# A change to a kernel

A Trainium2 kernel in raw Bass. Each change is traced through the code before it is run; then its result is given, and at the end why.

## The inputs

From the reference program:

~~~python
D_MODEL = 1024
BATCH = 1
SEQ = 1024
DEPTH = 1
DEC_BATCH = 8
DEC_SEQ = 8
PAST_LEN = 8192
PAGE_SIZE = 128
H_A = 4
DK_A = 128
DV_A = 128
CONV_A = 4
CHUNK_A = 64
H_B = 4
DH_B = 128
H_IDX = 8
D_IDX = 64
TOPK_MAX = 256
Q_BLOCK = 128
N_BUCKETS = 32
MAX_DIST = 2048
D_FF = 2816
CONV_F = 3
EPS = 1e-6
QKV_A = H_A * (2 * DK_A + DV_A)
IN_SIZES = (QKV_A, H_A, H_A, H_A * DV_A, 3 * H_B * DH_B, H_IDX * D_IDX, D_IDX, H_IDX, D_MODEL, D_MODEL)
IN_TOTAL = sum(IN_SIZES)
kernel_name = 'hybrid_deltanet_dsa_convffn_step'
_drawn_inputs = setup_inputs
def setup_inputs(seed: int = 0) -> dict:
    key = jax.random.key(seed)
    ks = jax.random.split(key, 32)
    f32 = jnp.float32
    n_pages = PAST_LEN // PAGE_SIZE
    n_used = DEC_BATCH * n_pages
    n_pool = n_used + n_used // 4
    def nrm(k, shape, scale):
        return jax.random.normal(k, shape, f32) * scale
    page_table = jax.random.permutation(ks[0], n_pool)[:n_used].reshape(DEC_BATCH, n_pages).astype(jnp.int32)
    dt = jnp.exp(jax.random.uniform(ks[13], (DEPTH, H_A), f32, math.log(1e-3), math.log(1e-1)))
    return {
        'x_prompt': nrm(ks[1], (BATCH, SEQ, D_MODEL), 1.0),
        'x_sample': nrm(ks[2], (DEC_BATCH, DEC_SEQ, D_MODEL), 1.0),
        'cache_k': nrm(ks[3], (DEPTH, n_pool, PAGE_SIZE, H_B, DH_B), 1.0),
        'cache_v': nrm(ks[4], (DEPTH, n_pool, PAGE_SIZE, H_B, DH_B), 1.0),
        'cache_idx_k': nrm(ks[5], (DEPTH, n_pool, PAGE_SIZE, D_IDX), 1.0),
        'state_a_conv': nrm(ks[6], (DEPTH, DEC_BATCH, CONV_A - 1, QKV_A), 1.0),
        'state_a_rec': nrm(ks[7], (DEPTH, DEC_BATCH, H_A, DK_A, DV_A), 0.1),
        'state_ffn_conv': nrm(ks[8], (DEPTH, DEC_BATCH, CONV_F - 1, 2 * D_FF), 1.0),
        'page_table': page_table,
        'w_in': nrm(ks[9], (DEPTH, D_MODEL, IN_TOTAL), D_MODEL ** -0.5),
        'conv_a_w': nrm(ks[10], (DEPTH, CONV_A, QKV_A), CONV_A ** -0.5),
        'a_log': jnp.log(jax.random.uniform(ks[11], (DEPTH, H_A), f32, 1.0, 16.0)),
        'dt_bias': dt + jnp.log(-jnp.expm1(-dt)),
        'norm_a_g': 1.0 + nrm(ks[12], (DEPTH, DV_A), 0.02),
        'w_proj_a': nrm(ks[14], (DEPTH, H_A * DV_A, D_MODEL), (H_A * DV_A) ** -0.5),
        'w_proj_b': nrm(ks[15], (DEPTH, H_B * DH_B, D_MODEL), (H_B * DH_B) ** -0.5),
        'w_out': nrm(ks[16], (DEPTH, D_MODEL, D_MODEL), D_MODEL ** -0.5),
        'rel_bias': nrm(ks[17], (N_BUCKETS, H_B), 0.5),
        'norm1_g': 1.0 + nrm(ks[18], (DEPTH, D_MODEL), 0.02),
        'norm2_g': 1.0 + nrm(ks[19], (DEPTH, D_MODEL), 0.02),
        'w_up': nrm(ks[20], (DEPTH, D_MODEL, 2 * D_FF), D_MODEL ** -0.5),
        'conv_f_w': nrm(ks[21], (DEPTH, CONV_F, 2 * D_FF), CONV_F ** -0.5),
        'conv_f_b': nrm(ks[22], (DEPTH, 2 * D_FF), 0.02),
        'w_down': nrm(ks[23], (DEPTH, D_FF, D_MODEL), D_FF ** -0.5),
        'final_g': 1.0 + nrm(ks[24], (D_MODEL,), 0.02),
    }
def setup_inputs(seed=0):
    import zlib
    import numpy as np
    out = dict(_drawn_inputs(seed))
    spreads = {}
    factors = {'norm_a_g': 8.0, 'norm2_g': 2.807, 'conv_f_b': 4.082, 'final_g': 8.119, 'rel_bias': 3.41}
    for name, (base, spread) in spreads.items():
        noise = np.random.default_rng([zlib.crc32(name.encode()), seed]).standard_normal(out[name].shape)
        drawn = base * np.exp(spread * noise) if base else spread * noise
        out[name] = __import__('jax').numpy.asarray(drawn.astype(out[name].dtype))
    for name, factor in factors.items():
        out[name] = (out[name] * factor).astype(out[name].dtype)
    return out
~~~

## The kernel

This version passes the check below. Parts that the changes do not touch are left out, as marked.

~~~python
from contextlib import ExitStack
import numpy as np
import concourse.bass as bass
from concourse import mybir
F32 = mybir.dt.float32
F32R = mybir.dt.float32r
BF16 = mybir.dt.bfloat16
I32 = mybir.dt.int32
U32 = mybir.dt.uint32
ALU = mybir.AluOpType
ACT = mybir.ActivationFunctionType
AX = mybir.AxisListType
P = 128
DM, SEQ, DEC_B, DEC_T = 1024, 1024, 8, 8
NS = DEC_B * DEC_T
T = SEQ + NS
KD = DM // P
H, DH = 4, 128
HI, DI = 8, 64
PAST, PAGE = 8192, 128
N_PAGES = PAST // PAGE
TOPK = 256
NT = SEQ // P
FF = 2816
FC = FF // P
EPS = 1e-6
N_BUCKETS, MAX_DIST = 32, 2048
CK_ROWS = 640 * PAGE
CI_ROWS = 640 * 8
ARENA = 53000
NEG, MARK = -1e30, -3e38
FAR = 1e6
TOKENS = [(0, 512), (512, 512), (1024, NS)]
A_CH = 3 * H
PR_Z, PR_Q, PR_K, PR_GA, PR_GB, PR_N = 12, 16, 20, 24, 32, 40
REV = SEQ + P
VEC = {}
def _vec_columns():
    at = 0
# ... lines 40 to 45 left out
CONSTS = ["IDN", "ONES", "UP", "UPS", "ST", "STS", "BLK", "CAU", "NEW", "L0", "L1", "L2", "L3", "L4", "L5", "L6",
          "THR", "BEQ", "IOT"]
C_AT = {n: i * P for i, n in enumerate(CONSTS)}
N_CONST = len(CONSTS) * P
# ... lines 50 to 70 left out
    for lev in range(7):
# ... lines 72 to 88 left out
    const = np.concatenate([np.asarray(c[n], np.float32) for n in CONSTS], axis=1)
# ... lines 90 to 97 left out
def program(nc, a, o, s):
    with ExitStack() as ctx:
        def sb(name, n, dt=F32, parts=P):
            return ctx.enter_context(nc.sbuf_tensor(name, [parts, n], dt))
        def lasting(name):
            return ctx.enter_context(nc.semaphore(name))
        phase = []
        def sem(name):
            phase.append(nc.alloc_semaphore(name))
            return phase[-1]
# ... lines 108 to 116 left out
        rest = early.enter_context(nc.sbuf_tensor("rest", [P, ARENA - BASE], F32))
        psum = ctx.enter_context(nc.psum_tensor("psum", [P, 4096], F32))
        def at(off, n, dt=F32):
            assert off + n <= BASE or off >= BASE, (off, n)
            v = base[:, off:off + n] if off < BASE else rest[:, off - BASE:off - BASE + n]
            return v if dt == F32 else v.bitcast(dt)
        PP = [psum[:, 0:1536], psum[:, 1536:3072]]
        BK = [psum[:, k * 512:(k + 1) * 512] for k in range(8)]
        top = [0]
        def take(n):
            top[0] += n
            return top[0] - n
        const = at(take(N_CONST), N_CONST)
        vec = at(take(N_VEC), N_VEC)
        def C(name, rows=P, cols=P):
            return const[0:rows, C_AT[name]:C_AT[name] + cols]
        def V(name, k=0, n=1):
            return vec[:, VEC[name] + k:VEC[name] + k + n]
        def column(k, rows=P):
            return const[0:rows, C_AT["THR"] + k:C_AT["THR"] + k + 1]
        eps, qpos, newat, parity = column(64), column(65, NS), column(66, NS), column(67)
# ... lines 138 to 144 left out
        idx_cache = at(take(P), P, I32)
        new_sel = at(take(DEC_T), DEC_T)
        dist_t = at(take(P), P)
        lgs = at(take(512), 512)
        work = top[0]
        assert work + KD * T == BASE
        XN = at(take(KD * T), KD * T).rearrange("p (k t) -> p k t", t=T)
# ... lines 152 to 155 left out
        WB = [at(w, 4096).rearrange("p (k n) -> p k n", n=512) for w in (wb, wb2)]
# ... lines 157 to 159 left out
        STG = [at(stg + b * T, T) for b in range(4)]
        VST = [at(take(512), 512) for b in range(2)]
        z = take(KD * T)
        X = at(z, KD * T).rearrange("p (k t) -> p k t", t=T)
# ... lines 164 to 191 left out
        KG = [at(z + 4096, 4096).rearrange("p (n d) -> p n d", d=512), at(kg2, 4096).rearrange("p (n d) -> p n d", d=512)]
        QBC = [at(pg + b * 2048, 2048) for b in range(2)]
        QKS = at(take(512), 512).rearrange("p (c t) -> p c t", t=NS)
        ISC = [at(take(8), 8, I32) for b in range(2)]
        PDM = at(take(4), 4)
        LG8 = at(take(32), 32)
        assert top[0] <= ARENA, top[0]
        own_a, own_v, own_g, s_const = lasting("own_act"), lasting("own_dve"), lasting("own_pool"), lasting("consts_in")
        s_wix, s_x = sem("idx_weights_in"), sems("x_in", 4)
        s_sq, s_sqmm, s_std, s_xn = sem("squares"), sem("squares_summed"), sem("deviation"), sem("normed")
        s_full, s_free = sems("pp_full", 2), sems("pp_free", 2)
# ... lines 203 to 205 left out
        s_pt, s_pix, s_pg = sem("page_table_in"), sem("page_rows"), sems("pages_in", 4)
        s_ktp, s_kte, s_dot, s_dotp = sem("kt_psum"), sems("kt_out", 2), sems("dots_done", 2), sems("dots_psum", 2)
        s_rle, s_cmb, s_sce = sems("relu_out", 2), sems("combined", 2), sem("scores_out")
        s_nk, s_nke = sem("new_scores_psum"), sem("new_scores_out")
        s_load, _, s_sto = sems("weights_in", 2), None, sems("stored", 4)
        s_vps, s_vst, s_vo = sem("v_psum"), sems("v_staged", 2), sems("v_stored", 2)
        s_qks, s_qkp, s_qke, s_qso = sem("qk_sample_in"), sem("qk_sample_psum"), sem("qk_sample_out"), sem("qk_sample_stored")
        s_ptr, s_lists, s_ltp, s_idx = sem("page_rows_in"), sem("lists"), sem("lists_psum"), sem("indices")
        s_lg, s_rpe, s_rpu = sem("prompt_dots"), sems("prompt_relu", 2), sems("prompt_relu_used", 2)
        s_kgi, s_kgm, s_kgu = sems("keys_in", 2), sems("keys_times_queries", 2), sems("keys_summed", 2)
# ... lines 216 to 224 stand in the diff
                self.eng, self.s, self.n = eng, s, n
# ... lines 226 to 229 left out
            def settle(self):
                self.eng.wait_ge(self.s, self.n)
        def gather_rows(pool, own, ring, cache, s_in, s_u, isc, pdm, beside=None, then=None):
            own(pool.memset(pdm, 0.0))
            for b in range(2):
                own(pool.memset(ring[b], 0.0))
            n0 = own.n
# ... lines 237 to 265 stand in the diff
        with nc.Block() as block:
            @block.sync
            def _(sp):
                for q in range(4):
                    sp.dma_start(X[:, 2 * q:2 * q + 2, :], a["X"][:, 2 * q:2 * q + 2, :]).then_inc(s_x[q], 16)
                sp.dma_start(WIX, a["WIX"]).then_inc(s_wix, 16)
                sp.dma_start(WSM, a["WSM"]).then_inc(s_wix, 16)
                sp.dma_start(WB[0], a["WG"][0]).then_inc(s_load[0], 16)
# ... lines 274 to 316 left out
            def _(pool):
# ... lines 318 to 320 left out
                for j in range(8):
                    for g in range(4):
# ... lines 323 to 325 left out
                        pool.indirect_dma_start(
                            out=PG[g].rearrange("p o n -> p (o n)"), out_offset=None, in_=a["CI"],
# ... lines 328 to 340 stand in the diff
                pe.wait_ge(s_const, 32)
                uses = [0, 0]
                def project(b, K, weights, rhs, used=None):
                    n = uses[b] if used is None else used
                    if used is not None or n:
                        pe.wait_ge(s_free[b], n)
# ... lines 347 to 362 left out
                for t in range(NT + 2):
                    t0, n = (t * P, P) if t < NT else (SEQ, NS) if t == NT else (T - P, P)
# ... lines 365 to 432 left out
                for b in range(2):
                    pe.wait_ge(s_vst[b], 5 - b)
# ... lines 435 to 450 stand in the diff
                        r = slice(DI * (h % 2), DI * (h % 2) + DI)
                        if u >= 2:
                            pe.wait_ge(s_rpe[u % 2], u // 2)
                        for k0 in range(0, L, 512):
                            n = min(512, L - k0)
                            last = pe.matmul(psum[:, 1024 * (u % 2) + k0:1024 * (u % 2) + k0 + n],
                                             QI[r, h // 2, i * P:(i + 1) * P], KI[r, k0:k0 + n], start=True, stop=True)
# ... lines 458 to 473 stand in the diff
                own = Own(act, own_a)
                act.dma_start(const, a["CONST"]).then_inc(s_const, 16)
                act.dma_start(vec, a["VEC"]).then_inc(s_const, 16)
                for k in range(KD):
# ... lines 478 to 480 left out
                    act.activation(STG[k % 2], X[:, k, :], ACT.Square).then_inc(s_sq, 1)
# ... lines 482 to 500 left out
                with act.Fori(0, N_A // 2) as i:
                    for b in range(2):
                        for c in range(4):
                            act.wait_ge(s_sto[c], i * 32 + 16 * b)
                            act.wait_ge(s_full[c % 2], i * 4 + (U0 + 2 * b + c // 2 + 1))
                            act.activation(STG[c], PP[c % 2][:, 0:T], ACT.Copy).then_inc(s_free[c % 2], 1)
# ... lines 507 to 512 left out
                for b in range(2):
# ... lines 514 to 520 stand in the diff
                        if u >= 2:
                            act.wait_ge(s_rpu[u % 2], u // 2)
                        act.wait_ge(s_lg, u + 1)
                        act.activation(RP[u % 2][:, 0:L], psum[:, 1024 * (u % 2):1024 * (u % 2) + L], ACT.Relu,
                                       scale=wabs[:, i, h:h + 1]).then_inc(s_rpe[u % 2], 1)
# ... lines 526 to 534 stand in the diff
                        act.wait_ge(s_kgm[b], kg // 2 + 1)
# ... lines 536 to 540 left out
                        last.then_inc(s_kgu[b], 1)
# ... lines 542 to 544 left out
            def _(dve):
# ... lines 546 to 614 left out
                n0 = own.n
# ... lines 616 to 633 left out
                own(dve.tensor_copy(L["BV"][lo, :], L["LV"][up, ::-1]))
# ... lines 635 to 641 left out
                own(dve.tensor_tensor(L["LT1"][lo, :], L["LI"][lo, :], L["BI"][lo, :], ALU.subtract))
# ... lines 643 to 645 left out
                own(dve.tensor_tensor(L["LT1"][lo, :], L["LT1"][lo, :], L["LA"][lo, :], ALU.mult))
# ... lines 647 to 649 left out
                own(dve.tensor_scalar(L["KNEW"][lo, :], L["KEY"][lo, :], float(PAST), None, ALU.is_ge))
                own(dve.tensor_copy(KINT[lo, :], L["KEY"][lo, :]))
# ... lines 652 to 657 stand in the diff
# ... lines 658 to 662 left out
                n0 = own.n
                with dve.Fori(0, N_PAGES // 2) as r:
                    own.n = r * 4 + n0
                    for k in range(2):
                        dve.wait_ge(own_v, r * 4 + (n0 - 1 + k))
                        own(dve.tensor_scalar(L["LT2" if k else "LT1"][lo, :], L["KPG"][lo, :], C("IOT", NS)[:, bass.ds(r * 2 + k, 1)],
# ... lines 669 to 677 stand in the diff
                own(dve.tensor_scalar(L["LT2"][lo, :], L["KEY"][lo, :], newat, float(-PAST), ALU.subtract, ALU.add))
                own.settle()
                own(dve.scalar_tensor_tensor(out=L["LT1"][lo, :], in0=L["KNEW"][lo, :], scalar=FAR, in1=L["LT1"][lo, :], op0=ALU.mult, op1=ALU.add))
                dve.tensor_scalar(L["LT3"][lo, :], L["LT3"][lo, :], qpos, None, ALU.add).then_inc(s_lists, 1)
                for k0 in (0, 4):
                    own(dve.tensor_tensor(EQ4, L["LT2"][lo, :].unsqueeze(1).to_broadcast([NS, 4, TOPK]),
                                          C("THR", NS)[:, N_BUCKETS + k0:N_BUCKETS + k0 + 4].unsqueeze(2).to_broadcast([NS, 4, TOPK]), ALU.is_equal))
# ... lines 685 to 692 left out
                for i in range(2, NT):
# ... lines 694 to 705 left out
                    D = WK[i % 2][:, P * i:P * (i + 1)]
# ... lines 707 to 710 left out
                    n0 = own.n
# ... lines 712 to 714 left out
                        own(dve.tensor_scalar(DMY[:, 2 * k:2 * k + 2], C("ONES")[:, 0:2], 1.0, None, ALU.mult))
# ... lines 716 to 722 left out
                    own.n = n0 + TOPK
                    own.settle()
                    for k, (m8, W) in enumerate(pair):
# ... lines 726 to 742 stand in the diff
        OB = at(work + H * T, H * T).rearrange("p (h t) -> p h t", t=T)
        top[0] = work + 2 * H * T
        work2 = top[0]
        QKV = at(take(A_CH * T), A_CH * T).rearrange("p (c t) -> p c t", t=T)
# ... lines 747 to 752 stand in the diff
        CI = [at(take(CW), CW) for _ in range(3)]
        CV = [at(take(SEQ), SEQ) for _ in range(3)]
        SQ = [at(take(T), T) for _ in range(2)]
        NR = [at(take(T), T) for _ in range(2)]
        RT = [at(take(T), T) for _ in range(2)]
        RN = [c[:, 0:T] for c in CI]
        SIN = at(take(A_CH * NS), A_CH * NS).rearrange("p (c t) -> p c t", t=NS)
        SAS = at(take(A_CH * 3 * DEC_B), A_CH * 3 * DEC_B).rearrange("p (c t) -> p c t", t=3 * DEC_B)
        CIS = at(take(A_CH * NSC), A_CH * NSC).rearrange("p (c b t) -> p c b t", c=A_CH, b=DEC_B)
# ... lines 762 to 766 left out
        BUFS = ["KC", "VC", "R", "D", "GM", "ATT", "BM", "BL0", "BL1", "TI", "UI", "YS", "KBG", "KDC", "VB", "NW", "QD", "VN"]
        TILE = [{n: take(HD) for n in BUFS} for _ in range(2)]
        TILE.append(TILE[0])
# ... lines 770 to 781 stand in the diff
        s_gexp, s_gabs, s_gate, s_s0 = sem("decay_rate"), sem("gate_abs"), sem("gates"), sem("sample_state_in")
# ... lines 783 to 796 left out
        def await_stage(eng, x, who, stage, i=0):
# ... lines 798 to 820 left out
        s_rec, s_z, s_zs = sem("states_stored"), sems("z_in", 2), sems("z_silu", 2)
        s_osq, s_onp, s_one = sems("out_squares", 2), sems("out_norm_psum", 2), sems("out_norm", 2)
        s_on = sems("out_normed", 2)
        with nc.Block() as block:
            @block.sync
            def _(sp):
                sp.dma_start(SIN, s["PR"][0:A_CH, :, SEQ:T].rearrange("c p t -> p c t")).then_inc(s_si, 16)
                sp.dma_start(SAS, a["SA"]).then_inc(s_si, 16)
                with sp.Fori(0, 4) as i:
                    for b in range(3):
                        chunk = bass.ds(i * 2 + b, 1) if b < 2 else bass.ds(i + 8, 1)
                        sp.wait_ge(s_cv[b], i)
                        sp.dma_start(CI[b][:, 3:CW], s["PR"][chunk, :, :].rearrange("o p n -> p (o n)")).then_inc(s_ci[b], 16)
# ... lines 834 to 842 left out
                for h in range(H):
                    if h >= 2:
                        sp.wait_ge(s_on[h % 2], h // 2)
                    sp.dma_start(NR[h % 2], s["PR"][PR_Z + h]).then_inc(s_z[h % 2], 16)
                sp.wait_ge(s_rec, 32)
            @block.gpsimd
            def _(pool):
                own = Own(pool, own_g, counts["pool"])
# ... lines 851 to 859 left out
                with pool.Fori(0, NT // 2) as i:
# ... lines 861 to 863 left out
                    for x in range(2):
# ... lines 865 to 869 left out
# ... lines 870 to 880 stand in the diff
                with pe.Fori(0, 4) as i:
# ... lines 882 to 1050 left out
                for h in range(H):
                    b = h % 2
                    pe.wait_ge(s_osq[b], h // 2 + 1)
                    if h >= 2:
                        pe.wait_ge(s_ort[b], h // 2)
                    for t0, n in TOKENS:
                        last = pe.matmul(PP[b][:, t0:t0 + n], C("ONES"), SQ[b][:, t0:t0 + n], start=True, stop=True)
                    last.then_inc(s_onp[b], 1)
            @block.scalar
            def _(act):
                own = Own(act, own_a, counts["act"])
                act.activation(EXPA, V("alog", 0, H), ACT.Exp).then_inc(s_gexp, 1)
# ... lines 1063 to 1066 left out
                act.activation(GT1, GT1, ACT.Ln, bias=C("ONES")[:, 0:1]).then_inc(s_gexp, 1)
                counts["act"] = own.n
                act.wait_ge(s_cvs, 1)
                act.activation(QKV[:, :, SEQ:T], CVS.rearrange("p c b t -> p c (b t)"), ACT.Silu).then_inc(s_cvsa, 1)
# ... lines 1071 to 1155 left out
                for h in range(H):
                    b = h % 2
                    if h >= 2:
                        act.wait_ge(s_onp[b], h // 2)
                    act.activation(SQ[b], OA[:, h, :], ACT.Square).then_inc(s_osq[b], 1)
                    act.wait_ge(s_z[b], 16 * (h // 2 + 1))
                    act.activation(NR[b], NR[b], ACT.Silu).then_inc(s_zs[b], 1)
                    if h >= 2:
                        act.wait_ge(s_on[b], h // 2)
                    act.wait_ge(s_onp[b], h // 2 + 1)
                    act.activation(RT[b], PP[b][:, 0:T], ACT.Ln, scale=1.0 / DH, bias=eps).then_inc(s_ort[b], 1)
                    act.wait_ge(s_ort[b], h // 2 + 1)
                    act.activation(RN[b], RT[b], ACT.Exp, scale=-0.5).then_inc(s_one[b], 1)
            @block.vector
            def _(dve):
                own = Own(dve, own_v, counts["dve"])
                own(dve.tensor_tensor(G, smw[:, 0:NT + 1, 12:16], V("dtb", 0, H).unsqueeze(1).to_broadcast([P, NT + 1, H]), ALU.add))
# ... lines 1173 to 1180 left out
                own(dve.tensor_tensor(G, G, GT1, ALU.add))
# ... lines 1182 to 1187 stand in the diff
                own.settle()
                own(dve.tensor_copy(COAS[:, :, 3:27].rearrange("p c (b t) -> p c b t", t=3), CIS[:, :, :, 8:11]))
                taps = V("wa", 0, 4 * A_CH).rearrange("p (c j) -> p c j", j=4)
# ... lines 1191 to 1203 left out
                n0 = own.n
# ... lines 1205 to 1275 left out
                def values(x, i):
                    n, mat, tok, feat, bank, pm, pt, pf = shapes(x)
                    await_stage(dve, x, "pe", "vt", i)
                    done(x, "dve", dve.tensor_tensor(tok["VB"], pt[3], over_dims(SMALL[x]["GB"][0:n, H:2 * H], n), ALU.mult))
                def doubling(x, i, lev):
                    n, mat, tok, feat, bank, pm, pt, pf = shapes(x)
                    await_stage(dve, x, "pe", f"tu{lev}", i)
                    if lev < LEV[x]:
                        done(x, "dve", dve.tensor_tensor(mat["TI"], mat["TI"], pm[1], ALU.subtract))
                    done(x, "dve", dve.tensor_tensor(mat["UI"], mat["UI"], pm[2], ALU.subtract))
# ... lines 1286 to 1319 left out
                first_inverse(x, 0)
# ... lines 1321 to 1328 stand in the diff
                        if b >= 2:
                            dve.wait_ge(s_sps, b - 1)
                        dve.tensor_scalar(KDM[b % 2][0:NS, :], at(TILE[x]["KDC"], HD)[0:NS, :], C("BEQ", NS)[:, b:b + 1], None,
# ... lines 1332 to 1336 left out
                        dve.tensor_tensor(S0[:, k, :, :], S0[:, k, :, :], BK[4 + k % 2].rearrange("p (h e) -> p h e", h=H), ALU.add).then_inc(s_sns, 1)
                for h in range(H):
                    b = h % 2
                    dve.wait_ge(s_zs[b], h // 2 + 1)
                    own(dve.scalar_tensor_tensor(out=OA[:, h, :], in0=OA[:, h, :], scalar=V("gn"), in1=NR[b], op0=ALU.mult, op1=ALU.mult))
# ... lines 1342 to 1347 stand in the diff
        end_phase()
        top[0] = work2
        QF = at(take(H * T), H * T).rearrange("p (h t) -> p h t", h=H)
        KF = at(take(H * T), H * T).rearrange("p (h t) -> p h t", h=H)
# ... lines 1352 to 1359 stand in the diff
# ... lines 1360 to 1365 left out
        SRW = TOPK + DEC_T
# ... lines 1367 to 1373 stand in the diff
        BNR = at(take(H * DEC_T), H * DEC_T)[lo, :].rearrange("p (h t) -> p h t", h=H)
        DQ = at(take(DEC_T), DEC_T)[lo, :]
# ... lines 1376 to 1390 stand in the diff
                sp.dma_start(HOT[0:N_BUCKETS, :], a["HOT"]).then_inc(s_rel, 16)
# ... lines 1392 to 1406 stand in the diff
            @block.gpsimd
# ... lines 1408 to 1412 left out
            def _(pe):
# ... lines 1414 to 1422 left out
                pe.wait_ge(s_toc, H)
# ... lines 1424 to 1430 stand in the diff
                        last = pe.transpose(psum[0:NS, 2048 + h * TOPK + f * P:2048 + h * TOPK + (f + 1) * P], by_head[:, f, h, :], ident)
                last.then_inc(s_srp, 1)
                pe.wait_ge(s_sp, 1)
# ... lines 1434 to 1492 left out
            def _(act):
# ... lines 1494 to 1505 left out
                for u in range(NU + 2):
# ... lines 1507 to 1512 left out
                    if 1 <= u <= NU:
# ... lines 1514 to 1518 left out
                        act.activation(PTB[v % 2].rearrange("p k n -> p (k n)")[:, 0:L], psum[:, 2048:2048 + L], ACT.Copy).then_inc(s_tc, 1)
# ... lines 1520 to 1523 left out
                        act.activation(OB[:, h, i * P:(i + 1) * P], BK[6][:, 0:P], ACT.Copy).then_inc(s_oc, 1)
# ... lines 1525 to 1554 stand in the diff
                                      blk.unsqueeze(1).to_broadcast([NS, H, DEC_B, DEC_T]), ALU.mult))
                own(dve.tensor_scalar(DQ, C("THR", NS)[:, N_BUCKETS:N_BUCKETS + DEC_T], -1.0, qpos, ALU.mult, ALU.add))
# ... lines 1557 to 1577 left out
                dve.tensor_tensor(SR, SR, SM4[:, 0:H].unsqueeze(2).to_broadcast([NS, H, SRW]), ALU.subtract).then_inc(s_sx, 1)
                dve.wait_ge(s_se, 1)
# ... lines 1580 to 1583 left out
                own(dve.tensor_tensor(SR, SR, SM4[:, H:2 * H].unsqueeze(2).to_broadcast([NS, H, SRW]), ALU.mult))
# ... lines 1585 to 1591 stand in the diff
                    own(dve.reciprocal(RS[:, 2 * b + 1:2 * b + 2], RS[:, 2 * b:2 * b + 1]))
                    own.settle()
                    dve.tensor_scalar(LG[b][:, 0:L], LG[b][:, 0:L], RS[:, 2 * b + 1:2 * b + 2], None, ALU.mult).then_inc(s_pn, 1)
                dve.wait_ge(s_bt, 48)
# ... lines 1596 to 1634 left out
            def take(self, n):
                self.at += n
                assert self.at <= self.n, (self.at, self.n)
                return self.all[:, self.at - n:self.at]
# ... lines 1639 to 1645 left out
        with ExitStack() as stage:
# ... lines 1647 to 1656 left out
            with nc.Block() as block:
# ... lines 1658 to 1676 left out
                def _(pe):
                    uses = [0, 0]
# ... lines 1679 to 1881 left out
                            dve.tensor_scalar(STEP[:, 0:4], C("ONES")[:, 0:4], 1.0, None, ALU.mult).then_inc(own_v, 1)
# ... lines 1883 to 2042 left out
    const, comb, onehot = shape_constants()
# ... lines 2044 to 2104 left out
~~~

## The check

Each version is built for the chip and then run in the instruction-level simulator with its race detector on. The run must end, and the outputs must be finite and agree with the reference within bounds. A version can fail by a data race, a semaphore race, a deadlock, NaN or inf, wrong values, a read of memory that it has not written, or a refusal by the build. The simulator fills memory that was never written with NaN and refuses most reads of bytes that still belong to an earlier tile. The race detector takes semaphore waits and drains, with what follows from them, as order. Queue order serves between TensorE's matmuls and transposes, except in the row-tile case below; on another engine it does not order a compute instruction's write after an earlier compute instruction's read, whatever the distance. It also counts as data races, when nothing orders them, two engines on one PSUM bank and 32-partition quadrant, reads included; two matmuls from different row tiles of one tiling mode into one bank and quadrant; and two Pool instructions in which different Q7 cores both read or both write the same 16 partitions, the cores being counted from each operand's start partition. A wait on an engine's compute instruction covers its earlier compute instructions. Most reads of SBUF or PSUM bytes last written under another tensor's name are refused, padding included.

## Change 1, to the kernel above

~~~diff
--- before.py
+++ after.py
@@ -216,9 +216,9 @@
         s_qbc = sems("queries_in", 2)
         N_A = 6
         s_gp, s_gat = sem("gates_psum"), sem("gates_out")
-        K_POOL = 8
-        BESIDE = {3: "gkgg", 5: "kgkggkg", 7: "kgkgkgkgggggg"}
-        assert "".join(BESIDE.values()).count("g") == 16 and "".join(BESIDE.values()).count("k") == K_POOL
+        GATES_FIRST = 4
+        BESIDE = {3: "kgkg", 5: "kgkgkgkgkk", 7: "kgkgkgkgkkggkk"}
+        assert "".join(BESIDE.values()).count("g") == 16 - GATES_FIRST and "".join(BESIDE.values()).count("k") == 16
         U0 = 3
         class Own:
             def __init__(self, eng, s, n=0):
@@ -237,29 +237,22 @@
             def carry(k):
                 pool.wait_ge(own_g, i * 6 + (n0 + k))
                 pool.tensor_tensor(pdm[:, 2:4], pdm[:, 0:2], pdm[:, 0:2], ALU.add).then_inc(own_g, 1)
-            for first, last in ((0, K_POOL // 2), (K_POOL // 2, 8)):
-                with pool.Fori(first, last) as i:
+            with pool.Fori(0, 8) as i:
+                for b in range(2):
+                    pool.wait_ge(s_u[b], i)
+                    carry(3 * b)
+                    pool.tensor_copy(isc[b], idx_cache[:, bass.ds(i * 16 + 8 * b, 8)]).then_inc(own_g, 1)
+                    carry(3 * b + 2)
+                    if beside:
+                        beside(i, b)
+                    for n in range(8):
+                        pool.indirect_dma_start(out=ring[b][:, n, :], out_offset=None, in_=a[cache],
+                                                in_offset=bass.IndirectOffsetOnAxis(ap=isc[b][:, n:n + 1], axis=0),
+                                                bounds_check=CK_ROWS - 1, oob_is_err=False).then_inc(s_in[b], 16)
+                if then:
                     for b in range(2):
-                        pool.wait_ge(s_u[b], i)
-                        carry(3 * b)
-                        pool.tensor_copy(isc[b], idx_cache[:, bass.ds(i * 16 + 8 * b, 8)]).then_inc(own_g, 1)
-                        carry(3 * b + 2)
-                        if beside:
-                            beside(i, b)
-                        for n in range(8):
-                            pool.indirect_dma_start(out=ring[b][:, n, :], out_offset=None, in_=a[cache],
-                                                    in_offset=bass.IndirectOffsetOnAxis(ap=isc[b][:, n:n + 1], axis=0),
-                                                    bounds_check=CK_ROWS - 1, oob_is_err=False).then_inc(s_in[b], 16)
-                    if then and first == 0:
-                        for b in range(2):
-                            then(i, b)
+                        then(i, b)
             own.n = n0 + 48
-        def times_queries(eng, i, b):
-            eng.wait_ge(s_qbc[b], i * 16 + 16)
-            eng.wait_ge(s_kgi[b], i * P + P)
-            kv = KG[b].rearrange("p (q f) d -> p q f d", f=2)
-            eng.tensor_tensor(kv, kv, QBC[b].rearrange("p (q d) -> p q d", d=512).unsqueeze(2)
-                              .to_broadcast([P, 4, 2, 512]), ALU.mult).then_inc(s_kgm[b], 1)
         def alone(eng):
             eng.wait_ge(s_const, 32)
         counts = {}
@@ -328,13 +321,17 @@
                             in_offset=bass.IndirectOffsetOnAxis(ap=PIX[:, n:n + 1], axis=0),
                             bounds_check=CI_ROWS - 1, oob_is_err=False).then_inc(s_pg[g], 16)
                 pool.wait_ge(s_idx, 1)
-                def multiply(i, b):
-                    times_queries(pool, i, b)
+                def times_queries(i, b):
+                    pool.wait_ge(s_qbc[b], i * 16 + 16)
+                    pool.wait_ge(s_kgi[b], i * P + P)
+                    kv = KG[b].rearrange("p (q f) d -> p q f d", f=2)
+                    pool.tensor_tensor(kv, kv, QBC[b].rearrange("p (q d) -> p q d", d=512).unsqueeze(2)
+                                       .to_broadcast([P, 4, 2, 512]), ALU.mult).then_inc(s_kgm[b], 1)
                 def load_queries(i, b):
                     pool.dma_start(QBC[b], s["QS"][bass.ds(i * 8 + 4 * b, 4), :].rearrange("q n -> (q n)")
                                    .partition_broadcast(P)).then_inc(s_qbc[b], 16)
                 pool.wait_ge(s_qso, 32)
-                gather_rows(pool, own, KG, "CK", s_kgi, s_kgu, ISC, PDM, load_queries, multiply)
+                gather_rows(pool, own, KG, "CK", s_kgi, s_kgu, ISC, PDM, load_queries, times_queries)
                 counts["pool"] = own.n
             @block.tensor
             def _(pe):
@@ -435,16 +432,30 @@
                     for h in range(H):
                         last = pe.transpose(BK[6 + b][0:NS, h * P:(h + 1) * P], QKS[:, 4 * b + h, :], ident)
                     last.then_inc(s_qkp, 1)
+                def gate_chunk(g):
+                    w, c = (g // 4 + 1) % 2, g % 4
+                    if c == 0:
+                        pe.wait_ge(s_load[w], 16 * (g // 8) + (64 if w else 80))
+                    if g:
+                        pe.wait_ge(s_gat, g)
+                    for k in range(KD):
+                        for t0, n in TOKENS:
+                            last = pe.matmul(psum[:, 2048 + t0:2048 + t0 + n], WB[w][:, k, c * P:(c + 1) * P], XN[:, k, t0:t0 + n],
+                                             start=(k == 0), stop=(k == KD - 1))
+                    last.then_inc(s_gp, 1)
+                pe.wait_ge(s_qke, 2)
+                for b in range(2):
+                    pe.wait_ge(s_free[b], uses[b])
+                for g in range(GATES_FIRST):
+                    gate_chunk(g)
+                pe.wait_ge(s_gat, GATES_FIRST)
                 pe.wait_ge(s_lists, 1)
-                pe.wait_ge(s_qke, 2)
                 for n, name in enumerate(("LT1", "LT3")):
                     for hh in range(2):
                         last = pe.transpose(BK[6][:, (2 * n + hh) * NS:(2 * n + hh + 1) * NS],
                                             LST[name][0:NS, hh * P:(hh + 1) * P], ident[0:NS, 0:NS])
                 last.then_inc(s_ltp, 1)
-                for b in range(2):
-                    pe.wait_ge(s_free[b], uses[b])
-                u = g = 0
+                u, g = 0, GATES_FIRST
                 for i in range(2, NT):
                     L = P * (i + 1)
                     for h in range(HI):
@@ -458,16 +469,7 @@
                         last.then_inc(s_lg, 1)
                         u += 1
                     for _ in range(BESIDE.get(i, "").count("g")):
-                        w, c = (g // 4 + 1) % 2, g % 4
-                        if c == 0:
-                            pe.wait_ge(s_load[w], 16 * (g // 8) + (64 if w else 80))
-                        if g:
-                            pe.wait_ge(s_gat, g)
-                        for k in range(KD):
-                            for t0, n in TOKENS:
-                                last = pe.matmul(psum[:, 2048 + t0:2048 + t0 + n], WB[w][:, k, c * P:(c + 1) * P], XN[:, k, t0:t0 + n],
-                                                 start=(k == 0), stop=(k == KD - 1))
-                        last.then_inc(s_gp, 1)
+                        gate_chunk(g)
                         g += 1
             @block.scalar
             def _(act):
@@ -514,7 +516,13 @@
                     act.wait_ge(s_vo[b], 16 * (5 - b))
                     act.wait_ge(s_qkp, b + 1)
                     act.activation(VST[b][0:NS, :], BK[6 + b][0:NS, :], ACT.Copy).then_inc(s_qke, 1)
-                u = g = kg = 0
+                def gate_out(g):
+                    act.wait_ge(s_sto[g % 4], 16 * (N_A + g // 4))
+                    act.wait_ge(s_gp, g + 1)
+                    act.activation(STG[g % 4], psum[:, 2048:2048 + T], ACT.Sigmoid).then_inc(s_gat, 1)
+                for g in range(GATES_FIRST):
+                    gate_out(g)
+                u, g, kg = 0, GATES_FIRST, 0
                 for i in range(2, NT):
                     L = P * (i + 1)
                     for h in range(HI):
@@ -526,9 +534,7 @@
                         u += 1
                     for what in BESIDE.get(i, ""):
                         if what == "g":
-                            act.wait_ge(s_sto[g % 4], 16 * (N_A + g // 4))
-                            act.wait_ge(s_gp, g + 1)
-                            act.activation(STG[g % 4], psum[:, 2048:2048 + T], ACT.Sigmoid).then_inc(s_gat, 1)
+                            gate_out(g)
                             g += 1
                             continue
                         b = kg % 2
@@ -652,6 +658,7 @@
                 dve.wait_ge(s_ptr, 16)
                 own(dve.tensor_copy(PTR[lo, :], PTRI[lo, :]))
                 own(dve.memset(L["ACC"][lo, :], 0.0))
+                own(dve.memset(L["BV"][lo, :], 0.0))
                 own.settle()
                 kpi, koi = L["LA"][lo, :].bitcast(I32), L["LB"][lo, :].bitcast(I32)
                 own(dve.tensor_scalar(kpi, KINT[lo, :], 7, None, ALU.arith_shift_right))
@@ -669,9 +676,12 @@
                                               PTR[lo, bass.ds(r * 2 + k, 1)], ALU.is_equal, ALU.mult))
                     own.n = r * 4 + (n0 + 1)
                     for k in range(2):
-                        dve.wait_ge(own_v, r * 4 + (n0 + (2, 3)[k]))
-                        dve.tensor_tensor(L["ACC"][lo, :], L["ACC"][lo, :], L["LT2" if k else "LT1"][lo, :], ALU.add).then_inc(own_v, 1)
+                        dve.wait_ge(own_v, r * 4 + (n0 + 1 + k))
+                        acc = L["BV" if k else "ACC"][lo, :]
+                        dve.tensor_tensor(acc, acc, L["LT2" if k else "LT1"][lo, :], ALU.add).then_inc(own_v, 1)
                 own.n = n0 + 2 * N_PAGES
+                own.settle()
+                own(dve.tensor_tensor(L["ACC"][lo, :], L["ACC"][lo, :], L["BV"][lo, :], ALU.add))
                 own.settle()
                 own(dve.scalar_tensor_tensor(out=L["LT1"][lo, :], in0=L["ACC"][lo, :], scalar=float(PAGE), in1=L["KOF"][lo, :], op0=ALU.mult, op1=ALU.add))
                 own(dve.scalar_tensor_tensor(out=L["LT3"][lo, :], in0=L["KNEW"][lo, :], scalar=-100.0, in1=L["KEY"][lo, :], op0=ALU.mult, op1=ALU.subtract))
@@ -726,17 +736,10 @@
                         t = i - 1 + k
                         own(dve.tensor_scalar(mask[:, mask_at[t]:mask_at[t] + P * (t + 1)], W, 0.5 * MARK, NEG, ALU.is_gt, ALU.mult))
                     own.settle()
-                for g in range(K_POOL, 16):
-                    b = g % 2
-                    times_queries(dve, g // 2, b)
-                    dve.wait_ge(s_kgm[b], g // 2 + 1)
-                    for f in range(2):
-                        last = dve.tensor_reduce(lgs[:, f * TOPK + 4 * H * g:f * TOPK + 4 * H * (g + 1)].rearrange("p (q h) -> p q h", h=H),
-                                                 KG[b].rearrange("p (q f) (h d) -> p q f h d", f=2, h=H)[:, :, f, :, :], AX.X, ALU.add)
-                    last.then_inc(s_kgu[b], 1)
                 counts["dve"] = own.n
         end_phase()
         HD = H * DH
+        ASCALE = DH ** -0.5
         CW = T + 3
         NSC = DEC_B * (DEC_T + 3)
         OA = at(work, H * T).rearrange("p (h t) -> p h t", t=T)
@@ -747,6 +750,7 @@
         S0 = at(take(DEC_B * HD), DEC_B * HD).rearrange("p (b h e) -> p b h e", b=DEC_B, h=H)
         GATES = at(take(2 * (NT + 1) * H), 2 * (NT + 1) * H).rearrange("p (k t h) -> p k t h", k=2, h=H)
         G, BETA = GATES[:, 0, :, :], GATES[:, 1, :, :]
+        BKT, MNG, SBI = [at(work + H * T + c, n) for c, n in ((0, P), (P, P), (2 * P, HD))]
         GT1 = at(take((NT + 1) * H), (NT + 1) * H).rearrange("p (t h) -> p t h", h=H)
         EXPA = at(take(H), H)
         z2 = top[0]
@@ -770,12 +774,16 @@
         SMALL = [{n: at(take(8), 8) for n in ("GB", "GC", "EX", "GD", "BG")} for _ in range(2)]
         SMALL.append(SMALL[0])
         ST = [at(take(HD), HD) for _ in range(2)]
+        EQ = at(TILE[1]["KC"], N_BUCKETS * P).rearrange("p (m n) -> p m n", m=N_BUCKETS)
+        EQR = at(TILE[1]["KC"] + N_BUCKETS * P, N_BUCKETS * P).rearrange("p (m n) -> p m n", m=N_BUCKETS)
+        assert 2 * N_BUCKETS * P <= len(BUFS) * HD
         GBJ = at(take(DEC_B * H), DEC_B * H)
         ELS = at(take(DEC_B * H), DEC_B * H)
         KDM = [at(take(HD), HD) for _ in range(2)]
         assert top[0] <= ARENA, top[0]
         s_ci, s_cv, s_cva = sems("conv_in", 3), sems("conv_done", 3), sems("conv_silu", 3)
         s_si, s_cvs, s_cvsa, s_coa = sem("sample_conv_in"), sem("sample_conv"), sem("sample_silu"), sem("conv_state_stored")
+        s_bkt, s_eq, s_eqr, s_eqd = sem("buckets"), sem("buckets_one_hot"), sem("buckets_biased"), sem("bias_summed")
         s_qkn = sems("qk_normed", 2)
         s_nrt, s_ort = sems("norm_root", 2), sems("out_norm_root", 2)
         s_sqa, s_nmp, s_nme = sems("conv_squares", 2), sems("norm_psum", 2), sems("norm_out", 2)
@@ -870,11 +878,21 @@
                         done(x, "pool", pool.tensor_tensor(decayed, state, over_dims(SMALL[x]["EX"][:, 4:8], P), ALU.mult))
                 for lev in range(LEV[2] + 1):
                     blocks_of_level(2, lev, 0)
+                pool.wait_ge(s_eq, 1)
+                def biased(h):
+                    if h:
+                        pool.wait_ge(s_eqd, h)
+                    pool.tensor_tensor(EQR, EQ, V("rb", h * N_BUCKETS, N_BUCKETS).unsqueeze(2).to_broadcast([P, N_BUCKETS, P]),
+                                       ALU.mult).then_inc(s_eqr, 1)
+                biased(0)
+                biased(1)
                 pool.wait_ge(s_els, 1)
                 await_stage(pool, 2, "pe", "o")
                 for b in range(DEC_B):
                     ins = pool.tensor_tensor(S0[:, b, :, :], S0[:, b, :, :], over_dims(ELS[:, H * b:H * b + H], P), ALU.mult)
                     ins.then_inc(s_s0d, 1)
+                biased(2)
+                biased(3)
                 counts["pool"] = own.n
             @block.tensor
             def _(pe):
@@ -1182,6 +1200,14 @@
                 own.settle()
                 own(dve.scalar_tensor_tensor(out=G, in0=G, scalar=-1.0, in1=EXPA.unsqueeze(1).to_broadcast([P, NT + 1, H]),
                                              op0=ALU.mult, op1=ALU.mult))
+                own(dve.memset(BKT, 0.0))
+                n0 = own.n
+                with dve.Fori(0, N_BUCKETS - 1) as m:
+                    dve.wait_ge(own_v, m + n0)
+                    dve.scalar_tensor_tensor(out=BKT, in0=dist_t, scalar=const[:, bass.ds(m + C_AT["THR"], 1)], in1=BKT,
+                                             op0=ALU.is_ge, op1=ALU.add).then_inc(own_v, 1)
+                own.n = n0 + N_BUCKETS - 1
+                dve.tensor_scalar(MNG, dist_t, 0.0, NEG, ALU.is_lt, ALU.mult).then_inc(s_bkt, 1)
                 dve.wait_ge(s_si, 32)
                 own(dve.tensor_copy(CIS.rearrange("p c b t -> p (c b) t")[:, :, 3:11], SIN.rearrange("p c (b t) -> p (c b) t", t=DEC_T)))
                 own(dve.tensor_copy(CIS.rearrange("p c b t -> p (c b) t")[:, :, 0:3], SAS.rearrange("p c (b t) -> p (c b) t", t=3)))
@@ -1321,8 +1347,17 @@
                 attention(x, 0, QKV[:, 0:H, SEQ:T])
                 keys(x, 0)
                 values(x, 0)
-                for lev in (1, 2):
-                    doubling(x, 0, lev)
+                dve.wait_ge(s_bkt, 1)
+                dve.tensor_tensor(EQ, BKT.unsqueeze(1).to_broadcast([P, N_BUCKETS, P]),
+                                  C("THR")[:, N_BUCKETS:2 * N_BUCKETS].unsqueeze(2).to_broadcast([P, N_BUCKETS, P]), ALU.is_equal).then_inc(s_eq, 1)
+                def sum_bias(h):
+                    dve.wait_ge(s_eqr, h + 1)
+                    dve.tensor_reduce(SBI.rearrange("p (h n) -> p h n", h=H)[:, h, :], EQR.rearrange("p m n -> p n m"), AX.X,
+                                      ALU.add).then_inc(s_eqd, 1)
+                doubling(x, 0, 1)
+                doubling(x, 0, 2)
+                sum_bias(0)
+                sum_bias(1)
                 await_stage(dve, x, "dve", "kd")
                 for b in range(DEC_B + 2):
                     if b < DEC_B:
@@ -1342,6 +1377,13 @@
                     dve.wait_ge(s_one[b], h // 2 + 1)
                     own.settle()
                     dve.tensor_tensor(OA[:, h, :], OA[:, h, :], RN[b], ALU.mult).then_inc(s_on[b], 1)
+                    if h in (0, 1):
+                        sum_bias(h + 2)
+                dve.wait_ge(s_eqd, H)
+                lgv = lgs.rearrange("p (n h) -> p n h", h=H)
+                own(dve.scalar_tensor_tensor(out=lgv, in0=lgv, scalar=ASCALE, in1=SBI.rearrange("p (h n) -> p n h", h=H), op0=ALU.mult, op1=ALU.add))
+                own.settle()
+                own(dve.tensor_tensor(lgv, lgv, MNG.unsqueeze(2).to_broadcast([P, P, H]), ALU.add))
                 for b in range(2):
                     dve.wait_ge(s_on[b], 2)
                 counts["dve"] = own.n
@@ -1352,8 +1394,6 @@
         bias_at, v_at = take(H * SEQ), take(NT * HD)
         BIAS = at(bias_at, H * SEQ).rearrange("p (h j) -> p h j", h=H)
         VT = at(v_at, NT * HD).rearrange("p (t n) -> p t n", n=HD)
-        EQ = at(bias_at, N_BUCKETS * P).rearrange("p (m n) -> p m n", m=N_BUCKETS)
-        EQR = at(v_at, N_BUCKETS * P).rearrange("p (m n) -> p m n", m=N_BUCKETS)
         VSN = at(take(HD), HD)
         VG = [at(take(4096), 4096).rearrange("p (n d) -> p n d", d=HD) for _ in range(2)]
         ISC2 = [at(take(8), 8, I32) for _ in range(2)]
@@ -1367,7 +1407,6 @@
         SR = at(take(H * SRW), H * SRW)[0:NS, :].rearrange("p (h k) -> p h k", h=H)
         TOES, HOT = LG[0:2], LG[2]
         RELB = at(take(H), H)
-        BKT, MNG, SBI = at(take(P), P), at(take(P), P), at(take(HD), HD)
         lo = slice(0, NS)
         NX = at(take(H * NS), H * NS)[lo, :].rearrange("p (h b t) -> p h b t", h=H, b=DEC_B)
         BN = at(take(H * 64), H * 64)[lo, :].rearrange("p (h t m) -> p h t m", h=H, t=DEC_T)
@@ -1376,15 +1415,14 @@
         SM4 = at(take(8), 8)[lo, :]
         assert top[0] <= ARENA, top[0]
         s_rel, s_qkf, s_toep, s_toc, s_toe = sem("bias_rows_in"), sem("q_k_in"), sem("bias_psum"), sem("bias_row"), sems("bias_row_stored", 2)
-        s_bd, s_bt, s_kps, s_nd = sem("sample_bias"), sem("bias_and_values_in"), sem("k_stored"), sem("new_dots")
-        s_lg2, s_srp, s_sx, s_se, s_sp = sem("sample_logits"), sem("sample_rows"), sem("sample_shifted"), sem("sample_exp"), sem("sample_probs")
+        s_bt, s_kps, s_nd = sem("bias_and_values_in"), sem("k_stored"), sem("new_dots")
+        s_srp, s_sx, s_se, s_sp = sem("sample_rows"), sem("sample_shifted"), sem("sample_exp"), sem("sample_probs")
         s_ptp, s_pt2, s_nv, s_nvc = sem("sample_probs_psum"), sem("sample_probs_by_key"), sem("new_values"), sem("new_values_out")
         s_vgi, s_vgu = sems("values_in", 2), sems("values_used", 2)
         s_lgp, s_lgr, s_mx, s_ex, s_pn = sem("logits_psum"), sem("logits_read"), sem("maximum"), sem("exp_done"), sem("probs")
         s_tp, s_tc, s_ov, s_oc = sem("probs_transposed"), sem("probs_by_key"), sem("out_psum"), sem("out_copied")
         STEPS = [(i, h) for i in range(NT) for h in range(H)]
         NU = len(STEPS)
-        ASCALE = DH ** -0.5
         with nc.Block() as block:
             @block.sync
             def _(sp):
@@ -1392,15 +1430,14 @@
                 sp.dma_start(RELB[0:N_BUCKETS, :], a["RELB"]).then_inc(s_rel, 16)
                 sp.dma_start(QF, s["PR"][PR_Q:PR_Q + H].rearrange("c p t -> p c t")).then_inc(s_qkf, 16)
                 sp.dma_start(KF, s["PR"][PR_K:PR_K + H].rearrange("c p t -> p c t")).then_inc(s_qkf, 16)
+                sp.dma_start(VT, o["VP"].rearrange("(t p) n -> p t n", p=P)).then_inc(s_bt, 16)
+                sp.dma_start(VSN[0:NS, :], o["VS"]).then_inc(s_bt, 16)
                 for h in range(H):
                     sp.wait_ge(s_toc, h + 1)
                     sp.dma_start(s["TOE"][h], TOES[h % 2]).then_inc(s_toe[h % 2], 16)
                 for b in range(2):
                     sp.wait_ge(s_toe[b], 16 * H // 2)
-                sp.wait_ge(s_bd, 1)
                 sp.dma_start(BIAS, bass.AP(s["TOE"].tensor, P - 1, [[REV - 1, P], [P * REV, H], [1, SEQ]])).then_inc(s_bt, 16)
-                sp.dma_start(VT, o["VP"].rearrange("(t p) n -> p t n", p=P)).then_inc(s_bt, 16)
-                sp.dma_start(VSN[0:NS, :], o["VS"]).then_inc(s_bt, 16)
                 sp.wait_ge(s_qkf, 32)
                 sp.dma_start(o["KP"].rearrange("h p t -> p h t"), KF[:, :, 0:SEQ]).then_inc(s_kps, 16)
                 sp.wait_ge(s_kps, 16)
@@ -1424,7 +1461,6 @@
                 for h in range(H):
                     last = pe.matmul(BK[3][0:NS, h * NS:(h + 1) * NS], QF[:, h, SEQ:T], KF[:, h, SEQ:T], start=True, stop=True)
                 last.then_inc(s_nd, 1)
-                pe.wait_ge(s_lg2, 1)
                 by_head = lgs.rearrange("p (f q h) -> p f h q", f=2, h=H)
                 for h in range(H):
                     for f in range(2):
@@ -1525,30 +1561,6 @@
             @block.vector
             def _(dve):
                 own = Own(dve, own_v, counts["dve"])
-                own(dve.memset(BKT, 0.0))
-                n0 = own.n
-                with dve.Fori(0, N_BUCKETS - 1) as m:
-                    dve.wait_ge(own_v, m + n0)
-                    dve.scalar_tensor_tensor(out=BKT, in0=dist_t, scalar=const[:, bass.ds(m + C_AT["THR"], 1)], in1=BKT,
-                                             op0=ALU.is_ge, op1=ALU.add).then_inc(own_v, 1)
-                own.n = n0 + N_BUCKETS - 1
-                own.settle()
-                buckets = C("THR")[:, N_BUCKETS:2 * N_BUCKETS]
-                own(dve.tensor_tensor(EQ, BKT.unsqueeze(1).to_broadcast([P, N_BUCKETS, P]),
-                                      buckets.unsqueeze(2).to_broadcast([P, N_BUCKETS, P]), ALU.is_equal))
-                own(dve.tensor_scalar(MNG, dist_t, 0.0, NEG, ALU.is_lt, ALU.mult))
-                own.settle()
-                for h in range(H):
-                    rb = V("rb", h * N_BUCKETS, N_BUCKETS).unsqueeze(2).to_broadcast([P, N_BUCKETS, P])
-                    own(dve.tensor_tensor(EQR, EQ, rb, ALU.mult))
-                    own.settle()
-                    own(dve.tensor_reduce(SBI.rearrange("p (h n) -> p h n", h=H)[:, h, :], EQR.rearrange("p m n -> p n m"), AX.X, ALU.add))
-                    own.settle()
-                lgv = lgs.rearrange("p (n h) -> p n h", h=H)
-                own(dve.scalar_tensor_tensor(out=lgv, in0=lgv, scalar=ASCALE, in1=SBI.rearrange("p (h n) -> p n h", h=H), op0=ALU.mult, op1=ALU.add))
-                own.settle()
-                dve.tensor_tensor(lgv, lgv, MNG.unsqueeze(2).to_broadcast([P, P, H]), ALU.add).then_inc(s_lg2, 1)
-                dve.wait_ge(s_lg2, 1)
                 dve.wait_ge(s_nd, 1)
                 blk = C("BLK", NS, NS).rearrange("p (b t) -> p b t", b=DEC_B)
                 own(dve.tensor_tensor(NX, BK[3][lo, 0:H * NS].rearrange("p (h b t) -> p h b t", h=H, b=DEC_B),
@@ -1585,7 +1597,6 @@
                 own.settle()
                 dve.tensor_tensor(NX, SR[:, :, TOPK:SRW].unsqueeze(2).to_broadcast([NS, H, DEC_B, DEC_T]),
                                   blk.unsqueeze(1).to_broadcast([NS, H, DEC_B, DEC_T]), ALU.mult).then_inc(s_sp, 1)
-                dve.tensor_copy(DQ, DQ).then_inc(s_bd, 1)
                 def normalise(u):
                     L, b = P * (STEPS[u][0] + 1), u % 3
                     dve.wait_ge(s_ex, u + 1)
~~~

### Trace

1. Hunks, in order.
 - Phase 1: `GATES_FIRST = 4` and a new `BESIDE`.
 - Phase 1: `gather_rows` becomes one `Fori(0, 8)`, with `then` on every trip (KG, QBC, `s_kgm`).
 - Phase 1: PE and ACT do four gate chunks before the list transposes (PSUM 2048..3136, WB, STG, `s_gp`, `s_gat`).
 - Phase 1: the page sum on DVE is split over ACC and BV, and DVE's eight-group tail goes.
 - Phase 2: BKT, MNG, SBI move to `work + H * T`, and EQ, EQR to `TILE[1]`. Pool gains `biased`, DVE gains `sum_bias` and the `lgs` update, with semaphores `s_bkt`, `s_eq`, `s_eqr`, `s_eqd`.
 - Phase 3: bias work, `s_lg2` and `s_bd` go, and the VT and VSN loads move earlier.

2. `BESIDE` counts: "kgkg" has 2 k and 2 g; "kgkgkgkgkk" has 6 and 4; "kgkgkgkgkkggkk" has 8 and 6. Totals are 16 k and 12 g, and the assertion asks for 16 and 16-4. It holds.

3. Gather loop. Each trip makes three own increments per b, so six, matching `i * 6` and `n0 + 48`. Trip 0 waits `s_kgi` 128, trip 3 waits 512, trip 7 waits 1024, which is eight DMAs of 16 per trip. Refilling KG[b] waits `s_u[b] >= i`. ACT increments that after `s_kgm`, and `s_kgm` also follows the QBC read. ACT takes kg 0..15 in alternating b. At its first k (i=3) it needs `s_kgm[0] >= 1`, which needs no later ACT instruction. The cycle closes without deadlock.

4. Early gates. g=0: w=1, `s_load[1] >= 64`; g=4: w=0, `s_load[0] >= 80`; g=8: `s_load[1] >= 80`; g=12: `s_load[0] >= 96`. The chunks write 2048..3135, in banks 4, 5 and 6. `s_qke >= 2` clears bank 6 and the `s_free` waits clear PP. Does the list transpose into BK[6] meet ACT's sigmoid read? `pe.wait_ge(s_gat, GATES_FIRST)` closes that. The sync stream behind the weight loads is left out.

5. Page sum. In trip r the increments are LT1 4r+1, LT2 4r+2, ACC 4r+3, BV 4r+4 above n0. Rewriting LT1 waits n0+4r-1, the previous ACC add; LT2 waits n0+4r, the previous BV add. The adds wait n0+4r+1 and n0+4r+2, which cover their product and the previous partial sum. At r=0 the BV memset is below n0. Trip 31 ends at n0+128 = n0 + 2*64. The final add sits between settles, so it is ordered.

6. BKT loop: trip 0 waits n0, trip 15 waits n0+15, trip 30 waits n0+30, each the previous write. MNG then increments `s_bkt`, whose wait covers BKT. The three buffers take 768 of the 4352 columns between OA and QKV, the place of OB, and ACT is seen writing OB only in phase 3.

7. Handshake. `biased(0)` follows `s_eq`; `biased(1)` waits `s_eqd` 1; `sum_bias(0)` and `sum_bias(1)` wait `s_eqr` 1 and 2. Pool then decays S0 and runs `biased(2)` and `biased(3)`. `sum_bias(2)` and `sum_bias(3)` stand after OA heads 0 and 1. EQR is always reused after its reduction, and there is no cycle. EQ, however, must stay intact until `biased(3)` has read it.

8. Which bytes are EQ's? Count from `z2`, taken just before CI. CI has 3*1091 = 3273 columns and CV 3072, to 6345. SQ reaches 8521, NR 10697, RT 12873; SIN, SAS and CIS end at 14985. The two TILE sets are 18*512 = 9216 columns each. The line that sets `top[0]` before TILE is left out, so the question is whether TILE can lie beyond these buffers.

9. Space answers it. From `work`, 2*H*T is 8704, QKV 13056, S0 4096, GATES 72, GT1 36, EXPA 4: `z2` is at work+25968. Adding 14985 and the two TILE sets of 18432 gives 59385 above `work`, already past ARENA = 53000. The printed `assert top[0] <= ARENA` passes, so TILE must reuse the region from `z2`. Constants 2432, `idx_cache` 128, `new_sel` 8, `dist_t` 128 and `lgs` 512 put `work` at 3208 or more. After TILE come SMALL 80, ST 1024, GBJ and ELS 64, KDM 1024, so 2192. With TILE at `z2` + d: 3208+25968+d+18432+2192 = 49800+d, so d is at most 3200.

10. `TILE[1]["KC"]` therefore starts between 9216 and 12416, and EQ covers 4096 columns from there. RT[0] is 10697..11785 and RT[1] is 11785..12873. For every d in 0..3200 EQ overlaps RT[1]. With d=0, the natural reset to `z2`, EQ is 9216..13312 and also overlaps part of NR[0], all of NR[1] and all of RT[0]. A start before `z2` would cut into live QKV or gate buffers.

11. Are RT's writes ordered after the last EQ read? ACT at h=1 runs `act.activation(RT[b], PP[b][:, 0:T], ACT.Ln, ...)` after `s_z[1]` and `s_onp[1] >= 1`. The `s_on` wait applies only for h >= 2. Pool's `biased(3)` reads EQ after `s_eqd >= 3`, from `sum_bias(2)`, which DVE issues after OA head 0. Nothing printed on ACT, PE or sync waits for `s_eqr` 4 or `s_eqd` 4, and DVE's wait for `s_eqd` H comes only after all four heads.

12. Could left-out waits before ACT's output loop order it? They would have to follow `biased(3)`. That waits for `sum_bias(2)`, which stands after DVE's `s_one[0]` wait inside h=0, which ACT supplies inside that same loop. Such a wait before the loop would deadlock. Inside the loop the lines are printed whole and contain none. The pair ACT write of RT[1] and Pool read of EQ is therefore unordered.

13. With d=0 it is worse. Sync loads `NR[h % 2]` for h=0,1 without an EQ wait, and RT[0] is always written before `s_one[0]`, so before `biased(3)` reads. The one-hot would also be damaged, giving wrong biases for head 3.

14. Rest. The last `lgv` add has no semaphore wait after it in phase 2 that covers it, and PE's `s_lg2` wait is gone. Only the block end and `end_phase` order it, whose body is left out. The passing code likewise ended phase 1 on DVE with unwaited `lgs` reductions, and phase 3 read `lgs`. That is support, not proof. `s_bd` guarded BIAS and VT against EQ and EQR, which no longer live there.

15. Ranking: the first fault is the unordered overlap of Pool's late EQ reads with the output-norm buffers RT, probably NR too. It holds for every TILE placement that the arena allows. Damaged bias values come second, behind the race detector. The forecast is a data race in phase 2.

Verdict before the run: it fails with a data race (chance of passing: 10 in 100).

### Result

The version failed with a data race.

~~~text
RaceCondition: Single-core race (core 0)
WRITE(rest) without proper synchronization with prior op READ(rest) which is Pool instruction #334, but this WRITE is only synchronized with Pool instructions through #333. The current op is SDMA packets on HWDGE queue of SP (qSPDynamicHW) engines 0,1,2,3,4,5,6,7,8,9,10,11,12,13,14,15 (#90 on engine 0).
Prior Instruction I-3394 :  PL TensorTensor wait:S[bias_summed]>=2 out=[dt.float32@rest_set+30576:[[37999, 128], [1, 4096]]] in=[dt.float32@rest_set+26480:[[37999, 128], [1, 4096]], dt.float32@base_set+2753:[[15001, 128], [1, 32], [0, 128]]] op=AluOpType.mult  update:S[buckets_biased]++1
Current Instruction I-3289 :  SP DMACopy out=[dt.float32@rest_set+25785:[[37999, 128], [1, 1088]]] in=[dt.float32@tmp_PR_set+1671168:[[1088, 128], [1, 1088]]] queue=qSPDynamicHW mode=Copy oob_is_err=True cce_op=AluOpType.bypass single_packet=False ant_dge_precooked=True  update:S[z_in0]+=16
~~~

## Trying a fix

Step 13 found it: SP's load of `NR[0]` writes 25785..26873 of `rest`, while Pool's `biased(2)` (`bias_summed` >= 2) reads EQ, 26480..30576. EQ needs columns outside NR and RT; a wait on these late reads before the NR load would deadlock.

~~~diff
--- before.py
+++ after.py
@@ -751,5 +751,5 @@
         GATES = at(take(2 * (NT + 1) * H), 2 * (NT + 1) * H).rearrange("p (k t h) -> p k t h", k=2, h=H)
         G, BETA = GATES[:, 0, :, :], GATES[:, 1, :, :]
-        BKT, MNG, SBI = [at(work + H * T + c, n) for c, n in ((0, P), (P, P), (2 * P, HD))]
+        BKT, MNG = [at(work + H * T + N_BUCKETS * P + c, P) for c in (0, P)]
         GT1 = at(take((NT + 1) * H), (NT + 1) * H).rearrange("p (t h) -> p t h", h=H)
         EXPA = at(take(H), H)
@@ -775,7 +775,8 @@
         SMALL.append(SMALL[0])
         ST = [at(take(HD), HD) for _ in range(2)]
-        EQ = at(TILE[1]["KC"], N_BUCKETS * P).rearrange("p (m n) -> p m n", m=N_BUCKETS)
+        EQ = at(work + H * T, N_BUCKETS * P).rearrange("p (m n) -> p m n", m=N_BUCKETS)
         EQR = at(TILE[1]["KC"] + N_BUCKETS * P, N_BUCKETS * P).rearrange("p (m n) -> p m n", m=N_BUCKETS)
-        assert 2 * N_BUCKETS * P <= len(BUFS) * HD
+        SBI = at(TILE[1]["KC"] + 2 * N_BUCKETS * P, HD)
+        assert 2 * N_BUCKETS * P + HD <= len(BUFS) * HD
         GBJ = at(take(DEC_B * H), DEC_B * H)
         ELS = at(take(DEC_B * H), DEC_B * H)
~~~

EQ, BKT and MNG fill the 4352 columns of OB exactly, up to BASE. EQR stays at 30576..34672, past RT's end at 30137. SBI takes 34672..35184, the QD slot of `TILE[1]`; `s_eqr` orders its first write after Pool's EQR write over KDC, so likely after PE's last reads. Remaining risks are a left-out use of OB in phase 2 and a later fault that the race hid, such as the final `lgs` update. Chance of passing: 77 in 100.

The patched version passed the check.

The pass confirms that EQ clears the output-norm buffers. It cures the fault and keeps every overlap; it gives up OB's spare columns. That left-out lines spare OB and the QD slot was guessed; it was not run on a chip. "these late reads" is too wide: `biased(3)` would deadlock, but `biased(2)` needs, of the sums, only `sum_bias(1)`, which stands before the output loop. The last `lgs` add could still get an `own.settle()`.

## Why change 1 failed

The deciding rule comes from the message: an engine's read must be ordered before another agent's write of the same bytes. Before the change, the one-hot was built in phase 3, after `end_phase()`, away from the output-norm buffers. A chip would be harmed: the Trainium skill (Trainium Architecture — The Big Picture) says that engines synchronise only through semaphores, and ACT's write of RT[0] always precedes `biased(3)`, which then reads a damaged one-hot.

The trace in hindsight. Steps 10 and 13 decided it, and they hold. Step 9 rested on left-out lines and bounded the tile offset d by 3200; the message gives d=0, since 26480 - 9216 = 17264 and 17264 + 8521 = 25785, the DMA's start. Step 11 took RT[1] against `biased(3)`, while the reported pair is NR[0] against `biased(2)`. Step 13 names that load and the overlap, but only `biased(3)` as the reader; `biased(2)` is a late reader too. Step 14's doubt concerned the last `lgv` add. The patched version leaves that add as it was, and the body of `end_phase` is not printed, so the pass shows that the checker accepts it, but not what orders it.

To carry over. When work moves into an earlier phase and borrows space there, compute the absolute range of the borrowed buffer against every buffer still used in that phase, through all aliases. Then look for a wait, or a chain of waits, that puts each earlier use before the borrower's first write and each later write after its last read, DMA loads included.
